# A change to a kernel

A Trainium2 kernel in Tile for eight cores. Each change is traced through the code before it is run; then its result is given, and at the end why.

## The inputs

From the reference program:

~~~python
D_MODEL = 1024
BATCH = 1
SEQ = 256
DEPTH = 2
CHUNK = 64
Q_BLOCK = 128
ROPE_BASE = 10000.0
EPS = 1e-6
MLA_HEADS = 8
MLA_NOPE = 64
MLA_ROPE = 32
MLA_V = 64
MLA_Q_LORA = 256
MLA_KV_LORA = 128
FOX_HEADS = 8
FOX_DIM = 64
RET_HEADS = 4
RET_QK = 256
RET_V = 512
N_GROUPS = 4
EXPERTS_PER_GROUP = 8
N_EXPERTS = N_GROUPS * EXPERTS_PER_GROUP
TOP_K = 2
D_EXPERT = 512
MOE_BLOCK = 128
N_EVEN = (DEPTH + 1) // 2
N_ODD = DEPTH // 2
EVEN_IN = MLA_Q_LORA + MLA_KV_LORA + MLA_ROPE + 3 * FOX_HEADS * FOX_DIM + FOX_HEADS
EVEN_MIX = MLA_HEADS * MLA_V + FOX_HEADS * FOX_DIM
ODD_IN = 2 * RET_HEADS * RET_QK + 2 * RET_HEADS * RET_V
ODD_MIX = RET_HEADS * RET_V
kernel_name = 'hybrid_mla_fox_retention_hmoe'
_drawn_inputs = setup_float32
def setup_float32(seed: int = 0) -> dict:
    key = jax.random.key(0)
    ks = jax.random.split(key, 24)
    nrm = lambda k, shape, fan_in: jax.random.normal(k, shape, jnp.float32) * (fan_in ** -0.5)
    gain = lambda k, shape: 1.0 + 0.02 * jax.random.normal(k, shape, jnp.float32)
    return {
        'x': jax.random.normal(ks[0], (BATCH, SEQ, D_MODEL), jnp.float32),
        'ln_mix_e': gain(ks[1], (N_EVEN, D_MODEL)),
        'w_in_e': nrm(ks[2], (N_EVEN, D_MODEL, EVEN_IN), D_MODEL),
        'ln_q_e': gain(ks[3], (N_EVEN, MLA_Q_LORA)),
        'w_uq_e': nrm(ks[4], (N_EVEN, MLA_Q_LORA, MLA_HEADS * (MLA_NOPE + MLA_ROPE)), MLA_Q_LORA),
        'ln_kv_e': gain(ks[5], (N_EVEN, MLA_KV_LORA)),
        'w_ukv_e': nrm(ks[6], (N_EVEN, MLA_KV_LORA, MLA_HEADS * (MLA_NOPE + MLA_V)), MLA_KV_LORA),
        'b_f_e': 3.0 + 0.5 * jax.random.normal(ks[7], (N_EVEN, FOX_HEADS), jnp.float32),
        'w_out_e': nrm(ks[8], (N_EVEN, EVEN_MIX, D_MODEL), EVEN_MIX),
        'ln_mix_o': gain(ks[9], (N_ODD, D_MODEL)),
        'w_in_o': nrm(ks[10], (N_ODD, D_MODEL, ODD_IN), D_MODEL),
        'w_out_o': nrm(ks[11], (N_ODD, ODD_MIX, D_MODEL), ODD_MIX),
        'ln_ffn': gain(ks[12], (DEPTH, D_MODEL)),
        'w_rg': nrm(ks[13], (DEPTH, D_MODEL, N_GROUPS), D_MODEL),
        'b_rg': 0.01 * jax.random.normal(ks[14], (DEPTH, N_GROUPS), jnp.float32),
        'w_re': nrm(ks[15], (DEPTH, D_MODEL, N_EXPERTS), D_MODEL),
        'b_re': 0.01 * jax.random.normal(ks[16], (DEPTH, N_EXPERTS), jnp.float32),
        'w_gate': nrm(ks[17], (DEPTH, N_EXPERTS, D_MODEL, D_EXPERT), D_MODEL),
        'w_up': nrm(ks[18], (DEPTH, N_EXPERTS, D_MODEL, D_EXPERT), D_MODEL),
        'w_down': nrm(ks[19], (DEPTH, N_EXPERTS, D_EXPERT, D_MODEL), D_EXPERT),
        'ln_f': gain(ks[20], (D_MODEL,)),
    }
def setup_float32(seed=0):
    import zlib
    import numpy as np
    out = dict(_drawn_inputs(seed))
    spreads = {}
    factors = {'ln_q_e': 3.503, 'ln_f': 8.715, 'b_rg': 3.245, 'b_re': 3.544}
    for name, (base, spread) in spreads.items():
        noise = np.random.default_rng([zlib.crc32(name.encode()), seed]).standard_normal(out[name].shape)
        drawn = base * np.exp(spread * noise) if base else spread * noise
        out[name] = __import__('jax').numpy.asarray(drawn.astype(out[name].dtype))
    for name, factor in factors.items():
        out[name] = (out[name] * factor).astype(out[name].dtype)
    return out
def setup_inputs():
    return {k: jnp.asarray(v).astype(jnp.bfloat16) for k, v in setup_float32(0).items()}
~~~

## The kernel

This version passes the check below. Parts that the changes do not touch are left out, as marked.

~~~python
import numpy as np
import concourse.bass as bass
from concourse import mybir
BF = mybir.dt.bfloat16
F32 = mybir.dt.float32
I32 = mybir.dt.int32
ALU = mybir.AluOpType
ACT = mybir.ActivationFunctionType
AX = mybir.AxisListType
GROUPS = [list(range(8))]
EPS = 1e-6
NEG = -1e30
C = 32
LIMIT = C
DEPTH = 4
def input_shard_spec():
    e = (None, ("core_a", "core_b", "hbm"), None, None)
    return {"w_gate": e, "w_up": e, "w_down": e}
def _const_tables():
    p = np.arange(128)
    f = {}
    f["ident"] = np.eye(128)
    f["upper"] = (p[:, None] < p[None, :]).astype(np.float32)
    f["chunkmask"] = np.where((p[None, :] // 64) <= (p[:, None] // 64), 0.0, NEG)
    f["causal"] = np.where(p[None, :] <= p[:, None], 0.0, NEG)
    f["stackI"] = (p[:, None] % 16 == p[None, :]).astype(np.float32)
    f["pair"] = ((p[:, None] % 16 == p[None, :] % 16) & (p[:, None] // 32 == p[None, :] // 32)).astype(np.float32)
    pos = np.arange(256, dtype=np.float32)
    inv = 10000.0 ** (-np.arange(16, dtype=np.float32) / 16)
    ang = (pos[None, :] * inv[:, None]).astype(np.float32)
    co, si = np.tile(np.cos(ang), (2, 1)), np.tile(np.sin(ang), (2, 1))
    sc = 96.0 ** -0.5
    mla = np.stack([np.concatenate([co, co]) * sc, np.concatenate([si, si]) * sc, np.concatenate([co, si])], axis=1)
    inv = 10000.0 ** (-np.arange(128, dtype=np.float32) / 128)
    ang = (pos[None, :] * inv[:, None]).astype(np.float32)
    ret = np.stack([np.cos(ang), np.sin(ang)], axis=1)
    i = np.arange(256)
    dec = np.zeros((4, 128, 384), np.float32)
    for h in range(4):
        lg = np.log(1.0 - 2.0 ** (-5.0 - h))
        d = i[None, :] - p[:, None]
        m = np.where(d >= 0, np.exp(np.maximum(d, 0) * lg), 0.0) * (256 ** -0.5)
        dec[h, :, 0:256] = m
        dec[h, :, 256:384] = m[:, 0:128]
    return f, mla.astype(np.float32), ret.astype(np.float32), dec
BF_NAMES = ["ident", "upper", "chunkmask", "causal", "stackI", "pair"]
def kernel(tc, ins, outs):
    nc = tc.nc
    tabs, mla, ret, dec = _const_tables()
    np_bf = mybir.dt.np(BF) if hasattr(mybir.dt, "np") else __import__("ml_dtypes").bfloat16
    bf_blob = nc.inline_tensor(np.concatenate([tabs[n] for n in BF_NAMES], axis=1).astype(np_bf), name="bf_blob")
    mla_blob = nc.inline_tensor(mla, name="mla_blob")
    ret_blob = nc.inline_tensor(ret, name="ret_blob")
    dec_blob = nc.inline_tensor(dec, name="dec_blob")
    pid = nc.sync.partition_id()
    pid_v = nc.vector.partition_id()
    ld = nc.sync.dma_start
    with (
        tc.sbuf_pool(name="sb", bufs=1) as sb,
        tc.sbuf_pool(name="wp", bufs=4) as wp,
        tc.psum_pool(name="pp", bufs=8) as pp,
    ):
        TAGS = {
            "xin": "m0", "wq1": "m0", "xg": "m1", "wk1": "m1", "xgl": "m2", "sqj": "m4", "wv1": "m2", "wc": "m3", "wg1": "m3",
            "hv": "m4", "ag1": "m5", "Ys": "m5", "XT": "m4", "wqkv": "m6", "wo1": "m6",
            "c32": "hallt", "hall": "hallt", "cn": "m4", "X2": "m4", "Ys2": "m5", "sg2": "f0", "P2": "f1", "Pw2": "f2", "hid2": "f3", "PwT2": "h3", "mlat": "rettm", "rett": "rettm", "rs": "rsd", "decay": "rsd", "x_own": "xofb", "fb": "xofb", "dgf": "hsd", "hsend": "hsd",
            "sg0": "wf64", "sg1": "wkp", "hh0": "wuq2", "ml": "f0", "xf0": "f0", "xf1": "f1", "xf2": "f2", "xf3": "f3", "tCq": "f0", "qa": "f1", "tSq": "f1", "kc": "f2", "tCk": "f2", "sq2": "f3", "tSk": "f3", "fall": "m4",
            "roq": "g0", "k32": "g0", "q32": "g1", "rok": "g1", "z": "g2", "og": "g2", "za": "g3", "sqo": "g3",
            "cum": "g4", "v1": "g4", "onef": "g5", "ST": "g5", "fin": "g6", "hf32": "g6",
            "wout": "h0", "sgl": "h0", "P0": "h1", "P1": "h2", "PT0": "h3", "PT1": "h4",
        }
        def T(shape, dt, name):
            return sb.tile(shape, dt, name=name, tag=TAGS.get(name, name))
        def bank(dt=F32):
            return pp.tile([128, 512] if dt == F32 else [128, 1024], dt, name="bank", tag="bank")
        xin = T([128, 2, 1024], BF, "xin")
        x_v = ins["x"][0].rearrange("(t p) d -> p t d", p=128)
        identt = T([128, 128], BF, "identt")
        lnT = T([128, 43], BF, "lnT")
        bfc = T([128, 5, 128], BF, "bfc")
        w_in = ins["w_in_e"][0].rearrange("(p k) n -> p k n", k=8)
        wc = T([128, 8, 416], BF, "wc")
# ... lines 83 to 86 left out
        bfb = T([66, 1], BF, "bfb")
        mlat = T([128, 3, 256], F32, "mlat")
        wout = T([128, 1024], BF, "wout")
        x_own = T([32, 1024], BF, "x_own")
        wrg = T([128, 2, 8, 4], BF, "wrg")
        wre = T([128, 2, 8, 32], BF, "wre")
        br = T([1, 2, 36], BF, "br")
        ld2 = nc.scalar.dma_start
        ld(out=xin[:, 0, :], in_=x_v[:, 0, :])
        ld2(out=identt[:], in_=bf_blob[:, 0:128])
        ld(out=xin[:, 1, :], in_=x_v[:, 1, :])
        ld2(out=lnT[:, 0:8], in_=ins["ln_mix_e"][0].rearrange("(p k) -> p k", k=8))
        ld2(out=wf8[:], in_=w_in[:, :, 1952:1960])
        ld(out=wc[:, 0:4, :], in_=w_in[:, 0:4, 0:416])
        ld(out=wc[:, 4:8, :], in_=w_in[:, 4:8, 0:416])
        for j in (1, 0, 2):
            ld(out=wqkv[:, :, j, :], in_=w_in[:, :, bass.ds(pid * 64 + (416 + 512 * j), 64)])
        ld2(out=lnT[:, 40:42], in_=ins["ln_q_e"][0].rearrange("(m p) -> p m", p=128))
        ld2(out=lnT[:, 42:43], in_=ins["ln_kv_e"][0].rearrange("(m p) -> p m", p=128))
        ident = identt[:]
        upper, cmask, causal = (bfc[:, i, :] for i in range(3))
        stackI = bfc[:, 3, 0:16]
        pairm = bfc[:, 4, :]
        bulk_log = []
        def after(d, name):
            tc.add_manual_dep(d.ins, name, mybir.DependencyInfo(mybir.DependencyClass.Sync, mybir.DependencyReason.DATA),
                              reason="order of the bulk loads")
        small = []
        def bulk(out, in_, gate=None):
            d = ld(out=out, in_=in_)
            if len(bulk_log) >= DEPTH:
                after(d, bulk_log[-DEPTH].ins.name)
            if gate is not None:
                after(d, gate.ins.name)
            bulk_log.append(d)
            for o, i in small[:2]:
                ld(out=o, in_=i)
            del small[:2]
        def load_in(t, src, gate=None):
            v = src.rearrange("(p k) n -> p k n", k=8)
            for j in range(4):
                bulk(t[:, 2 * j:2 * j + 2, :], v[:, 2 * j:2 * j + 2, :], gate)
        def load_g(l, e, gate=None):
            wg = wp.tile([128, 8, 512], BF, name="wg", tag="wg", bufs=5)
            load_in(wg, ins["w_gate"][l, e], gate)
            return wg
        def load_u(l, e, gate=None):
            wu = wp.tile([128, 8, 512], BF, name="wu", tag="wu")
            load_in(wu, ins["w_up"][l, e], gate)
            return wu
        def load_gu(l, e, gate=None):
            return load_g(l, e, gate), load_u(l, e, gate)
        def load_dn(l, e, gate=None):
            wd = wp.tile([128, 4, 1024], BF, name="wd", tag="wd")
            v = ins["w_down"][l, e].rearrange("(k p) n -> p k n", p=128)
            for j in range(4):
                bulk(wd[:, j, :], v[:, j, :], gate)
            return wd
        sm = lambda out, in_: small.append((out, in_))
        sm(out=wuq[:], in_=ins["w_uq_e"][0].rearrange("(k p) n -> p k n", p=128)[:, :, bass.ds(pid * 96, 96)])
        sm(out=wukv[:], in_=ins["w_ukv_e"][0][:, bass.ds(pid * 128, 128)])
        for j in range(2):
            sm(out=bfb[j:j + 1, :], in_=ins["b_f_e"][0:1, bass.ds(pid, 1)])
        sm(out=mlat[64:128, :, :], in_=mla_blob[:, :, :])
        sm(out=bfc[:], in_=bf_blob[:, 128:768].rearrange("p (n c) -> p n c", c=128))
        for j in range(2):
            sm(out=wout[64 * j:64 * j + 64, :], in_=ins["w_out_e"][0][bass.ds(pid * 64 + 512 * j, 64), :])
        for a in range(2):
            sm(out=x_own[16 * a:16 * a + 16, :], in_=ins["x"][0][bass.ds(pid * 16 + 128 * a, 16), :])
        sm(out=lnT[:, 16:32].rearrange("p (l k) -> p l k", l=2), in_=ins["ln_ffn"].rearrange("l (p k) -> p l k", k=8))
        sm(out=wre[:], in_=ins["w_re"].rearrange("l (p k) n -> p l k n", k=8))
        sm(out=wrg[:], in_=ins["w_rg"].rearrange("l (p k) n -> p l k n", k=8))
        sm(out=br[:, :, 0:4], in_=ins["b_rg"].rearrange("l (o n) -> o l n", o=1))
        sm(out=br[:, :, 4:36], in_=ins["b_re"].rearrange("l (o n) -> o l n", o=1))
        sm(out=lnT[:, 8:16], in_=ins["ln_mix_o"][0].rearrange("(p k) -> p k", k=8))
        sm(out=lnT[:, 32:40], in_=ins["ln_f"].rearrange("(p k) -> p k", k=8))
        gu0 = [load_gu(0, e) for e in range(4)]
        assert not small
        order = mybir.DependencyInfo(mybir.DependencyClass.NoSync, mybir.DependencyReason.DATA)
        act_state = {"set": None, "last": None}
        def act(out, in_, func, **kw):
            d = nc.scalar.activation(out, in_, func, **kw)
            tc.add_manual_dep(d.ins, act_state["set"].name, order, reason="table set")
            act_state["last"] = d
            return d
        def act_set(i):
            ins_ = mybir.InstLoadActFuncSet(act_func_set_id=i, name=nc.get_next_instruction_name(),
                                            engine=mybir.EngineType.Activation)
            nc.scalar.add_instruction(ins_)
            if act_state["last"] is not None:
                tc.add_manual_dep(ins_, act_state["last"].ins.name, order, reason="table set")
            act_state["set"] = ins_
# ... lines 179 to 181 left out
        ones = T([128, 128], BF, "ones")
        nc.gpsimd.memset(ones[:], 1.0)
        negones = T([66, 128], BF, "negones")
        nc.gpsimd.memset(negones[:], -1.0)
# ... lines 186 to 189 left out
        nm = T([66, 1], F32, "nm")
        nc.vector.tensor_scalar(nm[0:2, :], ident[0:2, 0:1], 1.0, None, op0=ALU.subtract)
        iota = T([128, 256], F32, "iota")
        nc.gpsimd.iota(iota[:], [[1, 256]], base=-1000, channel_multiplier=0, allow_small_or_imprecise_dtypes=True)
        onesf = T([128, 128], F32, "onesf")
        nc.gpsimd.memset(onesf[:], 1.0)
        identf = T([128, 128], F32, "identf")
        nc.gpsimd.tensor_copy(identf[:], ident)
        lnF = T([128, 43], F32, "lnF")
        wkp = T([128, 8, 64], BF, "wkp")
        nc.gpsimd.tensor_copy(wkp[:, :, 0:32], wc[:, :, 384:416])
        nc.gpsimd.tensor_scalar(wkp[:, :, 32:48], wc[:, :, 400:416], -1.0, None, op0=ALU.mult)
        nc.gpsimd.tensor_copy(wkp[:, :, 48:64], wc[:, :, 384:400])
        wf64 = T([128, 8, 64], BF, "wf64")
        nc.gpsimd.memset(wf64[:], 0.0)
        for j in range(2):
            nc.vector.tensor_copy(wf64[:, :, j:j + 1], wf8[:, :, bass.ds(pid_v, 1)])
        bfp = T([66, 1], F32, "bfp")
        nc.gpsimd.tensor_copy(bfp[0:2, :], bfb[0:2, :])
# ... lines 209 to 211 left out
        nc.gpsimd.tensor_copy(wuq2[:, 0, :, 96:128], wuq[:, :, 64:96])
        for o in (64, 96):
            nc.gpsimd.tensor_scalar(wuq2[:, 1, :, o:o + 16], wuq[:, :, 80:96], -1.0, None, op0=ALU.mult)
            nc.gpsimd.tensor_copy(wuq2[:, 1, :, o + 16:o + 32], wuq[:, :, 64:80])
        nc.gpsimd.memset(mlat[0:64, 0, :], 96.0 ** -0.5)
        nc.gpsimd.memset(mlat[0:64, 1, :], 0.0)
        wr = T([128, 2, 8, 36], F32, "wr")
        nc.gpsimd.tensor_copy(wr[:, :, :, 0:4], wrg[:])
        nc.gpsimd.tensor_copy(wr[:, :, :, 4:36], wre[:])
        def rsqrt(out, in_, scale=1.0):
            act(out, in_, ACT.Ln, bias=eps_t[0:out.shape[0], :], scale=scale)
            act(out, out, ACT.Exp, scale=-0.5)
        mm = nc.tensor.matmul
        pw = bank()
        for _ in range(22):
            mm(pw[:, 0:128], ones[:], ones[:], start=True, stop=True)
        xgh = T([128, 8, 256], BF, "xg")
        xgl = T([128, 8, 256], BF, "xgl")
# ... lines 230 to 234 left out
        for j in range(2):
            for tt in range(2):
                pt = bank(BF)
                for k in range(4):
                    nc.tensor.transpose(pt[:, k * 128:(k + 1) * 128],
                                        xin[:, tt, :].rearrange("p (q k) -> p k q", k=8)[:, 4 * j + k, :], ident)
                xf = T([128, 4, 128], F32, "xf%d" % (2 * tt + j))
                sl = (slice(None), slice(4 * j, 4 * j + 4), slice(tt * 128, (tt + 1) * 128))
                nc.vector.tensor_tensor(xf[:], pt[:, 0:512].rearrange("p (k t) -> p k t", k=4),
                                        lnT[:, 4 * j:4 * j + 4].unsqueeze(2).to_broadcast([128, 4, 128]), op=ALU.mult)
                nc.scalar.copy(xgh[sl], xf[:])
                xfs.append((sl, xf))
        for _ in range(12):
            mm(pw[:, 0:128], ones[:], ones[:], start=True, stop=True)
        for sl, xf in xfs:
            nc.vector.tensor_tensor(xgl[sl], xf[:], xgh[sl], op=ALU.subtract)
        for tt in range(2):
            nc.scalar.activation(sqj[:], xin[:, tt, :], ACT.Square, scale=1.0 / 32, accum_out=ms[:, tt:tt + 1])
        rsqrt(rsc[:], ms[:])
        nc.vector.tensor_scalar(ec[:], ms[:], EPS, EPS, op0=ALU.add, op1=ALU.mult)
        dgf = T([128, 2, 2, 128], F32, "dgf")
        for tt in range(2):
            nc.vector.tensor_scalar(dgf[:, 0, tt, :], identf[:], rsc[:, tt:tt + 1], None, op0=ALU.mult)
            nc.vector.tensor_scalar(dgf[:, 1, tt, :], identf[:], ec[:, tt:tt + 1], None, op0=ALU.mult)
        xhl = (xgh, xgl)
        pkv = bank()
# ... lines 261 to 268 left out
        for j in range(2):
            for tt in range(2):
                mm(prow[:, j * 256 + tt * 128:j * 256 + (tt + 1) * 128], onesf[:], dgf[:, j, tt, :], start=True, stop=True)
        rs = T([128, 512], F32, "rs")
        nc.vector.tensor_copy(rs[:], prow[:])
        epsx = rs[:, 256:512]
        sq2 = T([128, 3, 256], BF, "sq2")
        ones256 = T([128, 128], BF, "ones256")
        nc.gpsimd.memset(ones256[:], 1.0 / 256)
        ones128 = T([128, 128], BF, "ones128")
        nc.gpsimd.memset(ones128[:], 1.0 / 128)
        nc.gpsimd.tensor_copy(lnF[:, 40:43], lnT[:, 40:43])
        ml = T([128, 2, 256], F32, "ml")
        c32 = T([128, 3, 256], F32, "c32")
        cn = T([128, 2, 3, 256], BF, "cn")
        kc = T([128, 256], F32, "kc")
        nc.gpsimd.tensor_tensor(kc[64:128, :], mlat[64:128, 2, :], rs[64:128, 0:256], op=ALU.mult)
        for m in range(2):
            nc.scalar.activation(sq2[:, m, :], pqs[m][:, 0:256], ACT.Square)
        nc.scalar.activation(sq2[:, 2, :], pkv[:, 0:256], ACT.Square)
        pY = bank()
        def mm_Y(i):
            for k in range(8):
                for j, w in enumerate((wf64, wkp)):
                    mm(pY[64 * j:64 * j + 64, 0:256], w[:, k, :], xhl[i][:, k, :], start=i == 0 and k == 0, stop=i == 1 and k == 7,
                       skip_group_check=True)
# ... lines 295 to 311 left out
        nc.scalar.activation(zb, zz, ACT.Abs, bias=bfp[0:2, :])
        act(zb, zb, ACT.Exp, scale=-1.0)
        act(zb, zb, ACT.Ln, bias=1.0)
        for n, (j, src, mi) in enumerate(((2, pkv, 1), (0, pqs[0], 0), (1, pqs[1], 0))):
# ... lines 316 to 377 left out
        for a, (qk, vv, mask) in enumerate(kinds):
# ... lines 379 to 387 left out
            P = T([128, 384], BF, "P%d" % a)
# ... lines 389 to 400 left out
        for a, (qk, vv, mask) in enumerate(kinds):
            P, dgs = soft[a]
            pT = bank()
            PT = T([128, 384], BF, "PT%d" % a)
            r0 = 64 * (1 - a)
            for qt in range(2):
                for kt in range(qt + 1):
                    c0 = offq[qt] + kt * 128
                    mm(pT[:, c0:c0 + 128], P[:, c0:c0 + 128], dgs[qt][:], start=True, stop=True)
                c0, c1 = offq[qt], offq[qt] + 128 * (qt + 1)
                (nc.vector.tensor_copy if qt == 0 else nc.scalar.copy)(PT[:, c0:c1], pT[:, c0:c1])
            for qt in range(2):
                for kt in range(qt + 1):
                    c0 = offq[qt] + kt * 128
                    mm(po[r0:r0 + 64, qt * 128:(qt + 1) * 128], vv[:, kt, :], PT[:, c0:c0 + 128], start=kt == 0, stop=kt == qt)
                nc.vector.tensor_copy(mixT[r0:r0 + 64, qt * 128:(qt + 1) * 128],
                                                                      po[r0:r0 + 64, qt * 128:(qt + 1) * 128])
        head = pid // 2
        half = pid % 2
        wino = ins["w_in_o"][0].rearrange("(p k) n -> p k n", k=8)
        wino_l = {}
        def load_wino(name, off, gate):
            wino_l[name] = T([128, 8, 256], BF, name)
            for j in range(2):
                bulk(wino_l[name][:, 4 * j:4 * j + 4, :], wino[:, 4 * j:4 * j + 4, off], gate)
            return wino_l[name]
        ysend = T([128, 2, 1026], BF, "ysend")
        yrecv = T([128, 2, 1026], BF, "yrecv")
        def evac_y(banks, add=False):
            for i, (tt, n, pb) in enumerate(banks):
                dst = ysend[:, tt, 0:1024].rearrange("p (k q) -> p k q", k=8)[:, :, 64 * n:64 * n + 64]
                src = pb[:].rearrange("p (q k) -> p k q", k=8)
                if add:
                    nc.vector.tensor_tensor(dst, src, dst, op=ALU.add)
                elif i % 2 == 0:
                    nc.vector.tensor_copy(dst, src)
                else:
                    nc.scalar.copy(dst, src)
        trig = []
        def exchange(w):
            with tc.collective(replica_groups=GROUPS, shared_outs=[yrecv[:]], sems=2) as cc:
                r, snt = cc.sems
                inc = cc.remote_dma_broadcast_einops(
                    yrecv[:, :, 0:w], ysend[:, :, 0:w], remote_sem=r, local_sem=snt, rearrange="R (S t) a f -> S (R t) a f")
                trig.append(cc.last_trigger)
                cc.wait_inc(snt, nc.gpsimd.remote_dma_broadcast_local_sem_inc, acquire_for_writing=[ysend[:]], block_collective=True)
                cc.wait_inc(r, inc, acquire=[yrecv[:]])
        def reduce_y(fold):
            pr = bank()
            for k in range(8):
                for a in range(2):
                    mm(pr[:, k * 32 + 16 * a:k * 32 + 16 * a + 16], yrecv[:, a, k * 128:(k + 1) * 128], fold[a],
                       start=True, stop=True, skip_group_check=True)
            return pr
        def warm(n, lhsT, rhs):
            pj = bank()
            for _ in range(n):
                mm(pj[0:lhsT.shape[-1], 0:rhs.shape[-1]], lhsT, rhs, start=True, stop=True)
        def allgather(buf, src, **pat):
            with tc.collective(replica_groups=GROUPS, shared_outs=[buf[:]], sems=2) as cc:
                r, snt = cc.sems
                inc = cc.remote_dma_broadcast_einops(buf[:], src, remote_sem=r, local_sem=snt, **pat)
                trig.append(cc.last_trigger)
                cc.wait_inc(snt, nc.gpsimd.remote_dma_broadcast_local_sem_inc, acquire_for_writing=[src], block_collective=True)
                cc.wait_inc(r, inc, acquire=[buf[:]])
        nsq = T([128, 8, 32], BF, "nsq")
        xgn = T([128, 8, 32], F32, "xgn")
        rsn = T([128, 32], F32, "rsn")
        hf32 = T([128, 8, 32], F32, "hf32")
        plain_fold = (stackI, stackI)
        def add_residual(fold=plain_fold):
            pr = reduce_y(fold)
            nc.vector.tensor_tensor(xres[:], pr[:, 0:256].rearrange("p (k t) -> p k t", k=8), xres[:], op=ALU.add)
        def norm_own(g0, out):
            nc.scalar.activation(nsq[:], xres[:], ACT.Square)
            nc.vector.tensor_tensor(xgn[:], xres[:], lnT[:, g0:g0 + 8].unsqueeze(2).to_broadcast([128, 8, 32]), op=ALU.mult)
            pn = bank()
            for k in range(8):
                mm(pn[:, 0:32], ones1k[:], nsq[:, k, :], start=k == 0, stop=k == 7)
            rsqrt(rsn[:], pn[:, 0:32])
            nc.vector.tensor_tensor(out, xgn[:], rsn[:].unsqueeze(1).to_broadcast([128, 8, 32]), op=ALU.mult)
        xgb = T([128, 8, 32], BF, "xgb")
        hsend = T([32, 1056], BF, "hsend")
        hall = T([128, 2, 1056], BF, "hall")
        hsend_w = bfc[:].rearrange("p n c -> p (n c)")[:, 0:512]
        brb = T([32, 2, 36], F32, "brb")
        pbr = bank()
        mm(pbr[0:32, 0:72], ones[0:1, 0:32], br[:].rearrange("p l n -> p (l n)"), start=True, stop=True)
        nc.vector.tensor_copy(brb[:].rearrange("p l n -> p (l n)"), pbr[0:32, 0:72])
        def moe(l, gu, dn, after_ag):
            g0 = 16 + 8 * l
            lnb = lnT[:, g0:g0 + 8].unsqueeze(2).to_broadcast([128, 8, 32])
            nc.vector.tensor_tensor(xgn[:], xres[:], lnb, op=ALU.mult)
            nc.scalar.activation(nsq[:], xres[:], ACT.Square)
            nc.gpsimd.tensor_tensor(xgb[:], xres[:], lnb, op=ALU.mult)
            pn = bank()
# ... lines 497 to 502 left out
            for k in range(8):
                nc.tensor.transpose(ph[0:32, k * 128:(k + 1) * 128], xgb[:, k, :], ident)
            warm(5, hsend_w[:, 0:128], hsend_w[:])
            L = T([32, 36], F32, "L")
# ... lines 507 to 518 left out
            nc.vector.tensor_scalar(pen[:], L[:, 0:4], s8[:, 0:1], 0.0, op0=ALU.add, op1=ALU.is_lt)
            nc.vector.scalar_tensor_tensor(em[:], pen[:].unsqueeze(2).to_broadcast([32, 4, 8]), NEG,
                                           L[:, 4:36].rearrange("p (g e) -> p g e", g=4), op0=ALU.mult, op1=ALU.add)
            emf = em[:].rearrange("p g e -> p (g e)")
            nc.vector.tensor_reduce(s8[:, 2:3], emf, axis=AX.X, op=ALU.max, negate=True)
            nc.vector.max(m8[:], emf)
            nc.vector.reciprocal(s8[:, 4:5], s8[:, 1:2])
            nc.vector.tensor_scalar(hsend[:, 512:1024], ph[0:32, 512:1024], rq, None, op0=ALU.mult)
            act(ee[:], emf, ACT.Exp, bias=s8[:, 2:3])
            nc.vector.scalar_tensor_tensor(ee[:], emf, m8[:, 1:2], ee[:], op0=ALU.is_ge, op1=ALU.mult, accum_out=s8[:, 3:4])
            nc.vector.reciprocal(s8[:, 5:6], s8[:, 3:4])
            nc.vector.tensor_scalar(hsend[:, 1024:1056], ee[:], s8[:, 5:6], s8[:, 4:5], op0=ALU.mult, op1=ALU.mult)
            act_set(18)
            allgather(hall, hsend[:], repeat="R (a t) f -> S (R t) a f", sizes=dict(a=2))
            after_ag()
            warm(9, hsend[:, 1024:1056], hsend[:, 0:512])
            gates = hall[:, :, bass.ds(pid_v * 4 + 1024, 4)]
            s01 = T([128, 8], BF, "s01")
            nc.vector.tensor_scalar(s01[:].rearrange("p (a e) -> p a e", a=2), gates, 0.0, None, op0=ALU.is_gt)
            pp_ = bank()
            mm(pp_[:, 0:4], upper, s01[:, 0:4], start=True, stop=True)
            mm(pp_[:, 4:8], upper, s01[:, 4:8], start=True, stop=False)
            mm(pp_[:, 4:8], ones[:], s01[:, 0:4], start=False, stop=True)
            mm(pp_[:, 8:12], ones[:], s01[:, 0:4], start=True, stop=False)
            mm(pp_[:, 8:12], ones[:], s01[:, 4:8], start=False, stop=True)
            warm(2, hsend[:, 1024:1056], hsend[:, 0:512])
            posm = T([128, 8], F32, "posm")
            nc.vector.scalar_tensor_tensor(posm[:], s01[:], -1000.0, pp_[:, 0:8], op0=ALU.mult, op1=ALU.add)
            wn = T([128, 8], F32, "wn")
            sj = T([1, 1], F32, "sj")
            cnt = T([1, 1], I32, "cnt")
            def moe_round(rd):
                P = T([128, 8, C], BF, "Pm")
                nc.vector.tensor_tensor(P[:], iota[:, rd * C:(rd + 1) * C].unsqueeze(1).to_broadcast([128, 8, C]),
                                        posm[:].unsqueeze(2).to_broadcast([128, 8, C]), op=ALU.is_equal)
                if rd == 0:
                    nc.vector.tensor_copy(wn[:].rearrange("p (a e) -> p a e", a=2), gates)
                    nc.vector.tensor_reduce(cnt[:], pp_[0:1, 8:12], axis=AX.X, op=ALU.max)
                Pw = T([128, 8, C], BF, "Pw")
                nc.gpsimd.tensor_tensor(Pw[:], P[:], wn[:].unsqueeze(2).to_broadcast([128, 8, C]), op=ALU.mult)
                XT = T([128, 8, 128], BF, "XT")
                for b in range(2):
# ... lines 561 to 584 left out
                nc.vector.tensor_copy(PwT[:], pt[:, 0:256])
                def hid_T(h, hh):
                    ptb = bank(BF)
                    for m in range(2):
                        nc.tensor.transpose(ptb[:, m * 128:(m + 1) * 128], hh[:, m * 128:(m + 1) * 128], ident)
                    nc.vector.tensor_copy(hid[:, 2 * h:2 * h + 2, :], ptb[:, 0:256].rearrange("p (m c) -> p m c", m=2))
# ... lines 591 to 621 left out
                evac_y(pys, add=rd > 0)
            def wide_round(s0):
                n2 = 96
                for e in range(4):
# ... lines 626 to 650 left out
                    nc.scalar.activation(sg2[:], pg[:, 0:4 * n2], ACT.Silu)
                    hid2 = T([128, 4, n2], BF, "hid2")
                    nc.vector.tensor_tensor(hid2[:].rearrange("p m c -> p (m c)"), sg2[:], pu[:, 0:4 * n2], op=ALU.mult)
                    Ys2 = T([96, 1024], BF, "Ys2")
                    for n in range(2):
                        py = bank()
                        for m in range(4):
                            mm(py[0:n2, :], hid2[:, m, :], dn[e][:, m, n * 512:(n + 1) * 512], start=m == 0, stop=m == 3)
                        nc.vector.tensor_copy(Ys2[:, n * 512:(n + 1) * 512], py[0:n2, :])
                    for n in range(2):
                        for tt in range(2):
                            pb = bank()
                            mm(pb[:], PwT2[:, tt * 128:(tt + 1) * 128], Ys2[:, n * 512:(n + 1) * 512], start=True, stop=True)
                            evac_y([(tt, n, pb)], add=True)
            moe_round(0)
            rv = nc.values_load(cnt[0:1, 0:1], min_val=0, max_val=256,
                                skip_runtime_bounds_check_because="a count of at most 256 tokens")
            with tc.If(rv > LIMIT):
                moe_round(1)
                with tc.If(rv > 2 * LIMIT):
                    for s0 in (64, 160):
                        wide_round(s0)
            act_state["last"] = nc.scalar.copy(sj[:], ysend[0:1, 1, 0:1])
            act_set(6)
            exchange(1024)
        yb = []
        for tt in range(2):
            for n in range(2):
                pb = bank()
                mm(pb[:], mixT[:, tt * 128:(tt + 1) * 128], wout[:, n * 512:(n + 1) * 512], start=True, stop=True)
                yb.append((tt, n, pb))
        evac_y(yb)
        exchange(1024)
        t0 = trig[-1]
        warm(5, ysend[:, 1, 896:1024], ysend[:, 1, 0:512])
        dn0 = [load_dn(0, e, t0) for e in range(3)]
        add_residual()
        def rest1():
            t1 = trig[-1]
            dn0.append(load_dn(0, 3, t1))
            load_wino("wq1", bass.ds(head * 256, 256), t1)
            load_wino("wk1", bass.ds(head * 256 + 1024, 256), t1)
            load_wino("wv1", bass.ds(pid * 256 + 2048, 256), t1)
            load_wino("wg1", bass.ds(pid * 256 + 4096, 256), t1)
            for j in range(2):
                bulk(wo1[:, j, :], ins["w_out_o"][0][bass.ds(pid * 256 + 128 * j, 128), :], t1)
            bulk(rett[:], ret_blob[:, :, :], t1)
            bulk(decay[:], dec_blob[bass.ds(head, 1), :, :].rearrange("a p n -> p (a n)"), t1)
            gate1.append(load_g(1, 0, t1))
        gate1 = []
        wo1 = T([128, 2, 1024], BF, "wo1")
        rett = T([128, 2, 256], F32, "rett")
        cosr, sinr = rett[:, 0, :], rett[:, 1, :]
        decay = T([128, 384], F32, "decay")
        moe(0, gu0, dn0, rest1)
        wq1, wk1, wv1, wg1 = (wino_l[n] for n in ("wq1", "wk1", "wv1", "wg1"))
        up1 = [load_u(1, 0, trig[-1])]
        add_residual()
        h1 = T([128, 8, 32], BF, "h1")
        norm_own(8, h1[:])
        act_set(18)
# ... lines 712 to 716 left out
        gate1.append(load_g(1, 3, trig[-1]))
        warm(8, h1[:, 7, :], wq1[:, 0:2, :].rearrange("p k n -> p (k n)"))
        hv = T([128, 8, 256], BF, "hv")
        agv = ag1[:].rearrange("p r (k a t) -> p k a r t", k=8, a=2)
# ... lines 721 to 748 left out
        ST = T([128, 384], BF, "ST")
# ... lines 750 to 799 left out
        add_residual((fold1[:, 0, :], fold1[:, 1, :]))
        def rest3():
            for e in range(1, 4):
                dn1.append(load_dn(1, e, trig[-1]))
# ... lines 804 to 807 left out
        fb = T([32, 1024], BF, "fb")
# ... lines 809 to 823 left out
~~~

## The check

Each version is built for the chip and then run in the instruction-level simulator with its race detector on. The run must end, and the outputs must be finite and agree with the reference within bounds. A version can fail by a data race, a semaphore race, a deadlock, NaN or inf, wrong values, a read of memory that it has not written, or a refusal by the build. The simulator fills memory that was never written with NaN and refuses most reads of bytes that still belong to an earlier tile. Tile gives a tile its slot at its first write; tiles of one tag take their slots in the order in which the code first writes them, while other ready work may be reordered; a deadlock over slots is found when the kernel is built.

## Change 1, to the kernel above

~~~diff
--- before.py
+++ after.py
@@ -17,41 +17,30 @@
     e = (None, ("core_a", "core_b", "hbm"), None, None)
     return {"w_gate": e, "w_up": e, "w_down": e}
 def _const_tables():
-    p = np.arange(128)
-    f = {}
-    f["ident"] = np.eye(128)
-    f["upper"] = (p[:, None] < p[None, :]).astype(np.float32)
-    f["chunkmask"] = np.where((p[None, :] // 64) <= (p[:, None] // 64), 0.0, NEG)
-    f["causal"] = np.where(p[None, :] <= p[:, None], 0.0, NEG)
-    f["stackI"] = (p[:, None] % 16 == p[None, :]).astype(np.float32)
-    f["pair"] = ((p[:, None] % 16 == p[None, :] % 16) & (p[:, None] // 32 == p[None, :] // 32)).astype(np.float32)
     pos = np.arange(256, dtype=np.float32)
     inv = 10000.0 ** (-np.arange(16, dtype=np.float32) / 16)
     ang = (pos[None, :] * inv[:, None]).astype(np.float32)
-    co, si = np.tile(np.cos(ang), (2, 1)), np.tile(np.sin(ang), (2, 1))
-    sc = 96.0 ** -0.5
-    mla = np.stack([np.concatenate([co, co]) * sc, np.concatenate([si, si]) * sc, np.concatenate([co, si])], axis=1)
+    mla = np.concatenate([np.cos(ang), np.sin(ang)], axis=0)
     inv = 10000.0 ** (-np.arange(128, dtype=np.float32) / 128)
-    ang = (pos[None, :] * inv[:, None]).astype(np.float32)
+    ang = (pos[None, 0:128] * inv[:, None]).astype(np.float32)
     ret = np.stack([np.cos(ang), np.sin(ang)], axis=1)
-    i = np.arange(256)
-    dec = np.zeros((4, 128, 384), np.float32)
+    per = np.zeros((128, 4, 4), np.float32)
+    p = np.arange(128, dtype=np.float64)
     for h in range(4):
         lg = np.log(1.0 - 2.0 ** (-5.0 - h))
-        d = i[None, :] - p[:, None]
-        m = np.where(d >= 0, np.exp(np.maximum(d, 0) * lg), 0.0) * (256 ** -0.5)
-        dec[h, :, 0:256] = m
-        dec[h, :, 256:384] = m[:, 0:128]
-    return f, mla.astype(np.float32), ret.astype(np.float32), dec
-BF_NAMES = ["ident", "upper", "chunkmask", "causal", "stackI", "pair"]
+        per[:, h, 0] = lg
+        per[:, h, 1] = lg * (1000 - p) - np.log(16.0)
+        per[:, h, 2] = np.cos((128 * inv).astype(np.float32))
+        per[:, h, 3] = np.sin((128 * inv).astype(np.float32))
+    return np.eye(128), mla.astype(np.float32), ret.astype(np.float32), per
 def kernel(tc, ins, outs):
     nc = tc.nc
-    tabs, mla, ret, dec = _const_tables()
+    eye, mla, ret, per = _const_tables()
     np_bf = mybir.dt.np(BF) if hasattr(mybir.dt, "np") else __import__("ml_dtypes").bfloat16
-    bf_blob = nc.inline_tensor(np.concatenate([tabs[n] for n in BF_NAMES], axis=1).astype(np_bf), name="bf_blob")
+    eye_blob = nc.inline_tensor(eye.astype(np_bf), name="eye_blob")
     mla_blob = nc.inline_tensor(mla, name="mla_blob")
     ret_blob = nc.inline_tensor(ret, name="ret_blob")
-    dec_blob = nc.inline_tensor(dec, name="dec_blob")
+    per_blob = nc.inline_tensor(per, name="per_blob")
     pid = nc.sync.partition_id()
     pid_v = nc.vector.partition_id()
     ld = nc.sync.dma_start
@@ -63,7 +52,7 @@
         TAGS = {
             "xin": "m0", "wq1": "m0", "xg": "m1", "wk1": "m1", "xgl": "m2", "sqj": "m4", "wv1": "m2", "wc": "m3", "wg1": "m3",
             "hv": "m4", "ag1": "m5", "Ys": "m5", "XT": "m4", "wqkv": "m6", "wo1": "m6",
-            "c32": "hallt", "hall": "hallt", "cn": "m4", "X2": "m4", "Ys2": "m5", "sg2": "f0", "P2": "f1", "Pw2": "f2", "hid2": "f3", "PwT2": "h3", "mlat": "rettm", "rett": "rettm", "rs": "rsd", "decay": "rsd", "x_own": "xofb", "fb": "xofb", "dgf": "hsd", "hsend": "hsd",
+            "c32": "hallt", "hall": "hallt", "cn": "m4", "X2": "m4", "Ys2": "m5", "sg2": "f0", "P2": "f1", "Pw2": "f2", "hid2": "f3", "PwT2": "h3", "mlat": "rettm", "rett": "rettm", "rs": "rsd", "decay": "rsd", "cs": "xofb", "R": "m4", "rt": "wkp", "x_own": "xofb", "fb": "xofb", "dgf": "hsd", "hsend": "hsd",
             "sg0": "wf64", "sg1": "wkp", "hh0": "wuq2", "ml": "f0", "xf0": "f0", "xf1": "f1", "xf2": "f2", "xf3": "f3", "tCq": "f0", "qa": "f1", "tSq": "f1", "kc": "f2", "tCk": "f2", "sq2": "f3", "tSk": "f3", "fall": "m4",
             "roq": "g0", "k32": "g0", "q32": "g1", "rok": "g1", "z": "g2", "og": "g2", "za": "g3", "sqo": "g3",
             "cum": "g4", "v1": "g4", "onef": "g5", "ST": "g5", "fin": "g6", "hf32": "g6",
@@ -92,8 +81,11 @@
         wre = T([128, 2, 8, 32], BF, "wre")
         br = T([1, 2, 36], BF, "br")
         ld2 = nc.scalar.dma_start
+        head = pid // 2
         ld(out=xin[:, 0, :], in_=x_v[:, 0, :])
-        ld2(out=identt[:], in_=bf_blob[:, 0:128])
+        ld2(out=identt[:], in_=eye_blob[:, :])
+        cs = T([32, 256], F32, "cs")
+        ld2(out=cs[:], in_=mla_blob[:, :])
         ld(out=xin[:, 1, :], in_=x_v[:, 1, :])
         ld2(out=lnT[:, 0:8], in_=ins["ln_mix_e"][0].rearrange("(p k) -> p k", k=8))
         ld2(out=wf8[:], in_=w_in[:, :, 1952:1960])
@@ -147,8 +139,8 @@
         sm(out=wukv[:], in_=ins["w_ukv_e"][0][:, bass.ds(pid * 128, 128)])
         for j in range(2):
             sm(out=bfb[j:j + 1, :], in_=ins["b_f_e"][0:1, bass.ds(pid, 1)])
-        sm(out=mlat[64:128, :, :], in_=mla_blob[:, :, :])
-        sm(out=bfc[:], in_=bf_blob[:, 128:768].rearrange("p (n c) -> p n c", c=128))
+        per_t = T([128, 4], F32, "per_t")
+        sm(out=per_t[:], in_=per_blob[:, bass.ds(head, 1), :].rearrange("p h f -> p (h f)"))
         for j in range(2):
             sm(out=wout[64 * j:64 * j + 64, :], in_=ins["w_out_e"][0][bass.ds(pid * 64 + 512 * j, 64), :])
         for a in range(2):
@@ -195,6 +187,11 @@
         nc.gpsimd.memset(onesf[:], 1.0)
         identf = T([128, 128], F32, "identf")
         nc.gpsimd.tensor_copy(identf[:], ident)
+        R = T([32, 3, 128], F32, "R")
+        nc.gpsimd.memset(R[:], 0.0)
+        for j, c0, c1, src, g in ((0, 64, 128, 0, 96.0 ** -0.5), (1, 64, 128, 16, 96.0 ** -0.5), (2, 64, 96, 0, 1.0), (2, 96, 128, 16, 1.0)):
+            nc.gpsimd.tensor_scalar(R[:, j, c0:c1].rearrange("p (r t) -> p r t", t=16),
+                                    identf[0:32, src:src + 16].unsqueeze(1).to_broadcast([32, (c1 - c0) // 16, 16]), g, None, op0=ALU.mult)
         lnF = T([128, 43], F32, "lnF")
         wkp = T([128, 8, 64], BF, "wkp")
         nc.gpsimd.tensor_copy(wkp[:, :, 0:32], wc[:, :, 384:416])
@@ -215,6 +212,16 @@
             nc.gpsimd.tensor_copy(wuq2[:, 1, :, o + 16:o + 32], wuq[:, :, 64:80])
         nc.gpsimd.memset(mlat[0:64, 0, :], 96.0 ** -0.5)
         nc.gpsimd.memset(mlat[0:64, 1, :], 0.0)
+        nc.vector.tensor_reduce(stackI, ident.rearrange("p (r t) -> p t r", t=16), axis=AX.X, op=ALU.max)
+        nc.gpsimd.memset(causal, 0.0)
+        nc.gpsimd.affine_select(causal, causal, [[-1, 128]], ALU.is_ge, NEG, base=0, channel_multiplier=1)
+        nc.gpsimd.memset(cmask, 0.0)
+        nc.gpsimd.memset(bfc[0:64, 1, 64:128], NEG)
+        nc.gpsimd.affine_select(upper, ones[:], [[1, 128]], ALU.is_gt, 0.0, base=0, channel_multiplier=-1)
+        iv = ident.rearrange("p (a b t) -> p a b t", b=2, t=16)
+        pv = pairm.rearrange("p (a b t) -> p a b t", b=2, t=16)
+        for j in range(2):
+            nc.gpsimd.tensor_tensor(pv[:, :, j, :], iv[:, :, j, :], iv[:, :, 1 - j, :], op=ALU.add)
         wr = T([128, 2, 8, 36], F32, "wr")
         nc.gpsimd.tensor_copy(wr[:, :, :, 0:4], wrg[:])
         nc.gpsimd.tensor_copy(wr[:, :, :, 4:36], wre[:])
@@ -246,6 +253,9 @@
                 xfs.append((sl, xf))
         for _ in range(12):
             mm(pw[:, 0:128], ones[:], ones[:], start=True, stop=True)
+        pmt = [bank(), bank()]
+        for j in range(3):
+            mm(pmt[j // 2][:, (j % 2) * 256:(j % 2) * 256 + 256], R[:, j, :], cs[:], start=True, stop=True)
         for sl, xf in xfs:
             nc.vector.tensor_tensor(xgl[sl], xf[:], xgh[sl], op=ALU.subtract)
         for tt in range(2):
@@ -282,6 +292,8 @@
         c32 = T([128, 3, 256], F32, "c32")
         cn = T([128, 2, 3, 256], BF, "cn")
         kc = T([128, 256], F32, "kc")
+        nc.scalar.copy(mlat[64:128, 0:2, :], pmt[0][64:128, :].rearrange("p (j t) -> p j t", j=2))
+        nc.scalar.copy(mlat[64:128, 2, :], pmt[1][64:128, 0:256])
         nc.gpsimd.tensor_tensor(kc[64:128, :], mlat[64:128, 2, :], rs[64:128, 0:256], op=ALU.mult)
         for m in range(2):
             nc.scalar.activation(sq2[:, m, :], pqs[m][:, 0:256], ACT.Square)
@@ -415,8 +427,6 @@
                     mm(po[r0:r0 + 64, qt * 128:(qt + 1) * 128], vv[:, kt, :], PT[:, c0:c0 + 128], start=kt == 0, stop=kt == qt)
                 nc.vector.tensor_copy(mixT[r0:r0 + 64, qt * 128:(qt + 1) * 128],
                                                                       po[r0:r0 + 64, qt * 128:(qt + 1) * 128])
-        head = pid // 2
-        half = pid % 2
         wino = ins["w_in_o"][0].rearrange("(p k) n -> p k n", k=8)
         wino_l = {}
         def load_wino(name, off, gate):
@@ -466,7 +476,6 @@
         nsq = T([128, 8, 32], BF, "nsq")
         xgn = T([128, 8, 32], F32, "xgn")
         rsn = T([128, 32], F32, "rsn")
-        hf32 = T([128, 8, 32], F32, "hf32")
         plain_fold = (stackI, stackI)
         def add_residual(fold=plain_fold):
             pr = reduce_y(fold)
@@ -487,7 +496,7 @@
         pbr = bank()
         mm(pbr[0:32, 0:72], ones[0:1, 0:32], br[:].rearrange("p l n -> p (l n)"), start=True, stop=True)
         nc.vector.tensor_copy(brb[:].rearrange("p l n -> p (l n)"), pbr[0:32, 0:72])
-        def moe(l, gu, dn, after_ag):
+        def moe(l, gu, dn, after_ag, between=lambda: None):
             g0 = 16 + 8 * l
             lnb = lnT[:, g0:g0 + 8].unsqueeze(2).to_broadcast([128, 8, 32])
             nc.vector.tensor_tensor(xgn[:], xres[:], lnb, op=ALU.mult)
@@ -531,7 +540,7 @@
             act_set(18)
             allgather(hall, hsend[:], repeat="R (a t) f -> S (R t) a f", sizes=dict(a=2))
             after_ag()
-            warm(9, hsend[:, 1024:1056], hsend[:, 0:512])
+            warm(11, hsend_w[:, 0:128], hsend_w[:])
             gates = hall[:, :, bass.ds(pid_v * 4 + 1024, 4)]
             s01 = T([128, 8], BF, "s01")
             nc.vector.tensor_scalar(s01[:].rearrange("p (a e) -> p a e", a=2), gates, 0.0, None, op0=ALU.is_gt)
@@ -541,7 +550,7 @@
             mm(pp_[:, 4:8], ones[:], s01[:, 0:4], start=False, stop=True)
             mm(pp_[:, 8:12], ones[:], s01[:, 0:4], start=True, stop=False)
             mm(pp_[:, 8:12], ones[:], s01[:, 4:8], start=False, stop=True)
-            warm(2, hsend[:, 1024:1056], hsend[:, 0:512])
+            warm(3, hsend_w[:, 0:128], hsend_w[:])
             posm = T([128, 8], F32, "posm")
             nc.vector.scalar_tensor_tensor(posm[:], s01[:], -1000.0, pp_[:, 0:8], op0=ALU.mult, op1=ALU.add)
             wn = T([128, 8], F32, "wn")
@@ -663,6 +672,7 @@
                             mm(pb[:], PwT2[:, tt * 128:(tt + 1) * 128], Ys2[:, n * 512:(n + 1) * 512], start=True, stop=True)
                             evac_y([(tt, n, pb)], add=True)
             moe_round(0)
+            between()
             rv = nc.values_load(cnt[0:1, 0:1], min_val=0, max_val=256,
                                 skip_runtime_bounds_check_because="a count of at most 256 tokens")
             with tc.If(rv > LIMIT):
@@ -673,6 +683,9 @@
             act_state["last"] = nc.scalar.copy(sj[:], ysend[0:1, 1, 0:1])
             act_set(6)
             exchange(1024)
+        rett = T([128, 2, 256], F32, "rett")
+        cosr, sinr = rett[:, 0, :], rett[:, 1, :]
+        decay = T([128, 384], F32, "decay")
         yb = []
         for tt in range(2):
             for n in range(2):
@@ -684,6 +697,10 @@
         t0 = trig[-1]
         warm(5, ysend[:, 1, 896:1024], ysend[:, 1, 0:512])
         dn0 = [load_dn(0, e, t0) for e in range(3)]
+        bulk(rett[:, :, 0:128], ret_blob[:, :, :], t0)
+        act(decay[:, 0:256], iota[:], ACT.Exp, scale=per_t[:, 0:1], bias=per_t[:, 1:2])
+        nc.gpsimd.affine_select(decay[:, 0:256], decay[:, 0:256], [[1, 256]], ALU.is_ge, 0.0, base=0, channel_multiplier=-1)
+        nc.gpsimd.tensor_copy(decay[:, 256:384], decay[:, 0:128])
         add_residual()
         def rest1():
             t1 = trig[-1]
@@ -694,15 +711,17 @@
             load_wino("wg1", bass.ds(pid * 256 + 4096, 256), t1)
             for j in range(2):
                 bulk(wo1[:, j, :], ins["w_out_o"][0][bass.ds(pid * 256 + 128 * j, 128), :], t1)
-            bulk(rett[:], ret_blob[:, :, :], t1)
-            bulk(decay[:], dec_blob[bass.ds(head, 1), :, :].rearrange("a p n -> p (a n)"), t1)
             gate1.append(load_g(1, 0, t1))
         gate1 = []
         wo1 = T([128, 2, 1024], BF, "wo1")
-        rett = T([128, 2, 256], F32, "rett")
-        cosr, sinr = rett[:, 0, :], rett[:, 1, :]
-        decay = T([128, 384], F32, "decay")
-        moe(0, gu0, dn0, rest1)
+        def extend_rett():
+            pt_ = nc.gpsimd
+            rt = T([128, 2, 128], F32, "rt")
+            for j, (a, b, op) in enumerate(((0, 1, ALU.subtract), (1, 0, ALU.add))):
+                pt_.tensor_scalar(rett[:, j, 128:256], rett[:, a, 0:128], per_t[:, 2:3], None, op0=ALU.mult)
+                pt_.tensor_scalar(rt[:, j, :], rett[:, b, 0:128], per_t[:, 3:4], None, op0=ALU.mult)
+                pt_.tensor_tensor(rett[:, j, 128:256], rett[:, j, 128:256], rt[:, j, :], op=op)
+        moe(0, gu0, dn0, rest1, extend_rett)
         wq1, wk1, wv1, wg1 = (wino_l[n] for n in ("wq1", "wk1", "wv1", "wg1"))
         up1 = [load_u(1, 0, trig[-1])]
         add_residual()
~~~

### Trace

1. The hunks in order.
 - `_const_tables` now returns an identity, `mla` [32,256], `ret` [128,2,128] and `per` [128,4,4]. The bf16 tables and `dec` go.
 - TAGS: `cs` joins `xofb`, `R` joins `m4`, `rt` joins `wkp`.
 - Early loads: `identt` from `eye_blob`, `cs` from `mla_blob` on the ACT queue. `head` moves up.
 - Small loads: those of `mlat[64:128]` and of the whole `bfc` go. `per_t` comes.
 - `R` [32,3,128] is built on GpSimd.
 - `bfc` slices are built on VectorE and GpSimd: `stackI`, `causal`, `cmask`, `upper`, `pairm`.
 - Three fp32 matmuls go into two banks `pmt`. Two ACT copies fill `mlat[64:128]`.
 - `half` and `hf32` go. `moe` gains `between`.
 - Two `warm` calls switch from `hsend` to `hsend_w`.
 - `rett` and `decay` move before the first exchange. `decay` is computed, and `rett` columns 128..255 come from `extend_rett`.

2. `R` and the rotary table. `identf[0:32, src:src+16]` is 1 at p = src + t, so column c of `R[:, j, c0:c1]` selects row src + (c mod 16) of `cs`, whose rows 0..15 are cosines and 16..31 sines. For j = 0, columns 64..127 give cosine times 96^-0.5. For j = 1 they give sine with the same factor. For j = 2, columns 64..95 give cosine and 96..127 sine. That equals the old `mla` stack. `memset(R[:], 0.0)` covers columns 0..63. K = 32, M = 128 and N = 256 fit one half bank each.

3. Do two `start=True` matmuls in `pmt[0]` harm each other? The Trainium skill's PSUM page says that the first-matmul flag clears bits over the bank and leaves data. Columns 0..255 are complete before columns 256..511 are written, and nothing accumulates afterwards. The first half survives.

4. Slots for `cs` and `R`. Can `x_own`, which shares `xofb` with `cs`, stall the sync queue for ever? Its load waits for the three `pmt` matmuls. Those need `cs` and `identt` (ACT queue) and `R` (GpSimd after `identf`). They stand on PE behind transposes that need `xin`, loaded at the head of the sync queue. Every one of these loads precedes `x_own`, so no cycle appears. `sqj` takes `m4` after `R`; its first write stands after the `pmt` matmuls in the code. Banks up to there: `pw`, four `pt`, two `pmt`, seven of eight. The four `pt` free themselves through `xf`.

5. `mlat` readers. `scalar.copy(mlat[64:128, 0:2, :], ...)` and `mlat[64:128, 2, :]` stand before `gpsimd.tensor_tensor(kc[64:128, :], mlat[64:128, 2, :], ...)`. Rows 0..63 of planes 0 and 1 keep their memsets, and plane 2 in those rows was not loaded before either. ACT may read PSUM and write SBUF, so the copies are legal.

6. Values of the `bfc` slices.
 - `stackI`: the maximum over r of ident[p, 16r + t] is 1 when p mod 16 = t. A maximum accumulates no rounding.
 - `causal`: p - c >= 0 keeps 0, otherwise NEG. This matches the old table.
 - `cmask`: only p < 64 with c >= 64 is NEG. This matches.
 - `upper`: c - p > 0 keeps 1. This matches.
 - `pairm`: the two trips j = 0, 1 write both halves of every 32-column group, with 1 at the same residue and same group. All 128 columns are written.

7. Who writes every column of `bfc`? The removed load `sm(out=bfc[:], in_=bf_blob[:, 128:768]...)` filled all five planes. Now plane 0 is filled by `upper`, plane 1 by `cmask`, plane 2 by `causal` and plane 4 by `pairm`. Plane 3 gets only `stackI = bfc[:, 3, 0:16]`. The old table for `stackI` was 128 columns wide, so columns 16..127 of plane 3 used to hold loaded zeros. No printed line writes them now. `bfc` has its own tag, absent from TAGS, so no earlier tile left finite bytes there through a shared tag.

8. Does anything read those columns? `hsend_w = bfc[:].rearrange("p n c -> p (n c)")[:, 0:512]` spans planes 0 to 3, flat columns 0..511. Plane 3 is 384..511; written are 384..399, so 400..511 are unwritten, 112 columns on 128 partitions. In `moe`, `warm(5, hsend_w[:, 0:128], hsend_w[:])` streams all 512 as the moving operand. The stationary part, columns 0..127, is `upper` and is written. The changed calls `warm(11, hsend_w[:, 0:128], hsend_w[:])` and `warm(3, ...)` read the same range. The result `pj` is discarded, but the matmul operand itself is a read of never-written SBUF, which the simulator holds as NaN. The read is unconditional, on every core, from the first `moe(0, ...)`.

9. `decay`. `iota` holds c - 1000, so the exponent is lg(c - 1000) + lg(1000 - p) - ln 16 = lg(c - p) - ln 16, the old formula with 256^-0.5 = 1/16. For c < p the exponent is at most about 127 × 0.032, which stays finite, and `affine_select` then writes 0 there. Columns 256..383 copy 0..127. The `rsd` slot follows the readers of `rs`.

10. `rett`. The load fills columns 0..127. `extend_rett` forms cos·c − sin·s for j = 0 and sin·c + cos·s for j = 1 at offset 128, which are the angle-sum identities. Both products read only columns 0..127, so trip j = 1 does not see what trip j = 0 wrote. `rt` is 1024 bytes, the same as `wkp`, and is written after `moe_round(0)` and before the `If`. `moe_round` is partly left out, so its exact readers of `sg1` are not followed here. `per_t` is loaded among the small loads, well before.

11. Removed names: no printed line uses `half` or `hf32` after the change. Lines left out cannot be settled.

12. Weighing. Tables, slots and banks hold in the printed lines. The fault met first, and certain on every schedule, is step 8: the warm-up matmul in the first `moe` streams `bfc[:, 3, 16:128]`, which lost its only writer. Since `pj` is dropped, wrong outputs are not the expected sign. The forecast is a refusal at a read of unwritten memory; the nearest alternative is a NaN report on that same matmul.

Verdict before the run: it reads memory that it has not written, or goes out of bounds (chance of passing: 7 in 100).

### Result

The version read memory that it had not written, or went out of bounds.

~~~text
concourse.bass_interp.WorkerFailure: Worker process crashed during simulation: 1 (exit code 1), 2 (exit code 1), 3 (exit code 1), 4 (exit code 1), 5 (exit code 1), 6 (exit code 1), 7 (exit code 1), 8 (exit code 1)
Worker 1 raised RuntimeError: Attempt to read data for sbuf tensor bfc_110 (id: 9) accessed memory that's partially uninitialized
(The other workers' errors are in this exception's `raised`, and on stderr.)
~~~

## Trying a fix

Step 8 found it, with step 7 naming the lost writer. The message's `bfc_110` is the tile `bfc`, and "partially uninitialized" is its plane 3, columns 16..127: flat columns 400..511 of `hsend_w`. The message prints no range. All eight workers fail because the read is unconditional.

~~~diff
--- before.py
+++ after.py
@@ -216,4 +216,5 @@
         nc.gpsimd.memset(causal, 0.0)
         nc.gpsimd.affine_select(causal, causal, [[-1, 128]], ALU.is_ge, NEG, base=0, channel_multiplier=1)
+        nc.gpsimd.memset(bfc[:, 3, 16:128], 0.0)
         nc.gpsimd.memset(cmask, 0.0)
         nc.gpsimd.memset(bfc[0:64, 1, 64:128], NEG)
~~~

The memset restores the old zeros in columns 16..127 of plane 3 on all 128 partitions, so `hsend_w` is written throughout. It is disjoint from `stackI`, takes no slot and adds one GpSimd write that depends on no load. The remaining risk is a second fault behind the first: left-out readers of `decay`, `rett` or the `wkp` slot, or values near a bound. The printed parts of these hold, so passing is likely. Chance of passing: 87 in 100.

The patched version passed the check.

The run confirms the missing writer: with the memset of `bfc[:, 3, 16:128]` the check passes, so no second fault stood behind it in the simulator; the patched version was not run on a chip. The patch cures the read and keeps the whole change, at the price of one more GpSimd write. Ending the moving operand of the warm-up calls at flat column 400 would be another mend, not tried.

## Why change 1 failed

The deciding rule is the checker's: a plain matmul's operand is a read of every column that its view names, whether or not the product is used, and such a read of unwritten SBUF is refused. Before the change the one load of the whole `bfc` tile wrote columns that no slice named, and so protected every view of it.

The message names no instruction; the likely reader is `warm(5, hsend_w[:, 0:128], hsend_w[:])`, the first such read in the printed code.

On a chip the read would only feed stale bytes to a warm-up product. `pj` is never read, and by the PSUM page a later first matmul overwrites. Only the checker objects; not run.

The trace in hindsight. Steps 7 and 8 decided it, and both hold, the count of 112 unwritten columns included.

Step 10 left the readers of `sg1` in unprinted lines. The patched version keeps `rt` in the slot of `sg1` and passes, so the sharing holds under the check. Step 11 left uses of `half` and `hf32` in such lines. The failing run settles the names: it was built and reached the simulation, so no line executed in the build needed the removed definitions.

To carry over. When a load of a whole tile is replaced by instructions that build its named slices, list every view of that tile, warm-up operands included, and check that the new writers cover every partition and column of each view that is read.
